# A change to a kernel

A Trainium2 kernel in raw Bass. Each change is traced through the code before it is run; then its result is given, and at the end why.

## The inputs

From the reference program:

~~~python
D_MODEL = 1024
BATCH = 1
SEQ = 256
DEPTH = 2
CHUNK = 64
Q_BLOCK = 128
RMS_EPS = 1e-6
LN_EPS = 1e-5
ROPE_THETA = 500000.0
ROPE_FRACTION = 4
DIFF_HEADS = D_MODEL // 256
DIFF_HEAD_DIM = 64
DIFF_WIDTH = DIFF_HEADS * 2 * DIFF_HEAD_DIM
CONV_CHANNELS = D_MODEL - DIFF_WIDTH
CONV_WIDTH = 31
SSM_CHANNELS = D_MODEL // 4
SSM_GROUP = 16
SSM_GROUPS = SSM_CHANNELS // SSM_GROUP
SSM_STATE = 64
DT_MIN = 1e-3
DT_MAX = 1e-1
MLA_V_DIM = 128
MLA_HEADS = (D_MODEL - SSM_CHANNELS) // MLA_V_DIM
MLA_NOPE_DIM = 128
MLA_ROPE_DIM = 64
MLA_Q_RANK = D_MODEL // 4
MLA_KV_RANK = D_MODEL // 8
MLA_ROPE_THETA = 10000.0
D_FF = -(-8 * D_MODEL // (3 * 256)) * 256
EVEN_IN = 3 * DIFF_WIDTH + 2 * CONV_CHANNELS
ODD_IN = SSM_CHANNELS + MLA_Q_RANK + MLA_KV_RANK + MLA_ROPE_DIM
GRID_W = 64
CTX_LEN = 256
HEAD_DIM = 64
NA_HEADS = 8
NA_WIN_H = 8
NA_WIN_W = 16
GQA_Q_HEADS = 8
GQA_KV_HEADS = 2
GQA_REP = GQA_Q_HEADS // GQA_KV_HEADS
NA_WIDTH = NA_HEADS * HEAD_DIM
EPS = 1e-6
def setup_inputs(seed=0):
    out = dict(first_inputs(seed))
    for name, value in second_inputs(seed + 1).items():
        if name != "x":
            out[name + "_2"] = value
    return out
def setup_inputs(seed=0):
    import zlib
    import numpy as np
    out = dict(_drawn_inputs(seed))
    spreads = {}
    factors = {'l0_mix_post': 2.814,
     'l0_subln': 3.302,
     'l0_conv_ln_g': 3.852,
     'l0_conv_ln_b': 3.678,
     'l0_ffn_pre': 3.1,
     'l0_ffn_post': 4.4,
     'l1_mix_pre': 4.204,
     'l1_mix_post': 5.059,
     'l1_a_re': 8.0,
     'l1_a_im': 2.829,
     'l1_log_dt': 3.027,
     'l1_b_re': 4.218,
     'l1_b_im': 3.778,
     'l1_c_re': 3.853,
     'l1_c_im': 4.103,
     'l1_b_glu': 8.0,
     'l1_q_norm': 8.0,
     'l1_kv_norm': 5.542,
     'l1_ffn_pre': 4.02,
     'l1_ffn_post': 6.093,
     'b_mod_2': 5.56,
     'norm1_2': 8.0,
     'na_rpb_2': 8.0,
     'q_gain_2': 8.0,
     'k_gain_2': 8.0,
     'norm2_2': 5.361,
     'final_norm_2': 2.82}
    for name, (base, spread) in spreads.items():
        noise = np.random.default_rng([zlib.crc32(name.encode()), seed]).standard_normal(out[name].shape)
        drawn = base * np.exp(spread * noise) if base else spread * noise
        out[name] = __import__('jax').numpy.asarray(drawn.astype(out[name].dtype))
    for name, factor in factors.items():
        out[name] = (out[name] * factor).astype(out[name].dtype)
    return out
~~~

## The kernel

This version passes the check below. Parts that the changes do not touch are left out, as marked.

~~~python
from contextlib import ExitStack
import numpy as np
import concourse.bass as bass
from concourse import mybir
F32 = mybir.dt.float32
F32R = mybir.dt.float32r
I32 = mybir.dt.int32
ALU = mybir.AluOpType
ACT = mybir.ActivationFunctionType
AX_X = mybir.AxisListType.X
P = 128
D = 1024
SEQ = 256
TT = SEQ // P
KD = D // P
FF = -(-8 * D // (3 * 256)) * 256
HALF = 1024
RING = 6
LINE = 24
# ... lines 20 to 27 stand in the diff
NEG = -1.0e30
DH, DHEADS, DW = 64, D // 256, D // 2
CONV_C, CONV_W, CONV_T = D // 2, 31, (D // 2) // P
SSM_C, SSM_T, SSM_J = D // 4, (D // 4) // P, 8
MH, MN, MR, MV = 6, 128, 64, 128
HD, NAH, GQH, GKV = 64, 8, 8, 2
RPB_R, RPB_C = 15, 31
CTX, XS = 0, 1
ARENA = 18560
VEC = [("l0_mix_pre", 8), ("l0_ffn_pre", 8), ("l1_mix_pre", 8), ("l1_ffn_pre", 8), ("norm1_0", 8), ("norm1_1", 8),
       ("norm2_0", 8), ("norm2_1", 8), ("q_norm", 2), ("kv_norm", 1), ("dw_w", CONV_T * CONV_W), ("dw_b", CONV_T),
       ("ln_g", CONV_T), ("ln_b", CONV_T), ("b_glu", SSM_T), ("d_skip", SSM_T), ("a_re", SSM_J), ("a_im", SSM_J),
       ("log_dt", SSM_J), ("b_mod", 96), ("c", 16)]
ROW = [("subln", 128), ("lq1", 64), ("lk1", 64), ("lq2", 64), ("lk2", 64), ("q_gain_0", 64), ("k_gain_0", 64),
       ("q_gain_1", 64), ("k_gain_1", 64)]
CON = [("ident", 128), ("colmask", 64), ("cos_a", 16), ("sin_a", 16),
       ("cos_d", 64), ("sin_d", 64), ("cos_x", 64), ("sin_x", 64), ("modsum", 48), ("count", 16)]
def columns(table):
    at, out = 0, {}
    for name, n in table:
        out[name] = (at, at + n)
        at += n
    return out, at
VCOL, NV = columns(VEC)
RCOL, NR = columns(ROW)
CCOL, NC = columns(CON)
def constants():
    f = np.float32
    c = np.zeros((P, NC), f)
    def put(name, a):
        c[:, CCOL[name][0]:CCOL[name][1]] = np.asarray(a, f).reshape(P, -1)
    put("ident", np.eye(P))
    w, u = np.arange(P)[:, None] % 64, np.arange(64)[None, :]
    start = np.clip(w - 8, 0, 48)
    put("colmask", np.where((u >= start) & (u < start + 16), 0.0, NEG))
    strip, half = np.arange(P)[:, None] // 32, np.arange(48)[None, :] // 24
    put("modsum", (np.arange(P)[:, None] % 32 == np.arange(48)[None, :] % 24) & (strip % 2 == half))
    put("count", np.broadcast_to(np.arange(16), (P, 16)))
    def tokens(a):
        return a.reshape(TT, P, -1).transpose(1, 0, 2)
    def angles(rot, theta):
        inv = f(theta) ** (-np.arange(0, rot, 2, dtype=f) / f(rot))
        return np.arange(SEQ, dtype=f)[:, None] * inv[None, :]
    for name, a in (("a", angles(16, 500000.0)), ("d", angles(64, 10000.0))):
        put("cos_" + name, tokens(np.cos(a)))
        put("sin_" + name, tokens(np.sin(a)))
    inv = f(10000.0) ** (-np.arange(0, 32, 2, dtype=f) / f(32))
    t = np.arange(SEQ)
    a = np.concatenate([(t // 64).astype(f)[:, None] * inv, (t % 64).astype(f)[:, None] * inv], -1)
    put("cos_x", tokens(np.cos(a)))
    put("sin_x", tokens(np.sin(a)))
    return c
def lay_out(x):
    f = np.float32
    def cols(a):
        return np.asarray(a, f).reshape(-1, P).T
    v = {n: cols(x[n]) for n in ("l0_mix_pre", "l0_ffn_pre", "l1_mix_pre", "l1_ffn_pre")}
    for l in range(2):
        v[f"norm1_{l}"], v[f"norm2_{l}"] = cols(x["norm1_2"][l]), cols(x["norm2_2"][l])
# ... lines 87 to 108 left out
    return {
# ... lines 110 to 115 left out
        "x": np.asarray(x["x"]).reshape(SEQ, D), "ctx": np.asarray(x["ctx_2"]).reshape(SEQ, D),
# ... lines 117 to 124 left out
class Plan:
# ... lines 126 to 133 left out
            self.pair_no += (pair - self.pair_no) % 3
        self.first_pair[name] = self.pair_no
        self.pair_no += len(widths)
        self.first[name] = self.count
        tiles, col, rows = [], 0, w.shape[0] // P
        for n, width in enumerate(widths):
            col = at[n] if at else col
            tiles.append((col, width, []))
            col += width
        groups = k_groups or [range(half * rows // halves, (half + 1) * rows // halves) for half in range(halves)]
        for ks in groups:
            for n, (col, width, parts) in enumerate(tiles):
                step = min(rows, {512: 2, 256: 4, 192: 4, 384: 2}[width])
                for k in ks[::step]:
                    self.source[self.count] = (w, k, step, col, width)
                    parts.append((self.count, k, step))
                    self.count += 1
                    if n in modulated:
                        self.modulation_chunk(*modulated[n])
        self.tiles[name] = tiles
        self.tile_no[name] = self.evacuated
        self.evacuated += len(tiles)
    def ffn(self, name, gate, up, down):
        self.order.append(name)
        self.first[name] = self.count
        self.source[name] = (gate, up, down)
        self.count += FF_CH
    def modulation(self, name, l, w, n):
        self.order.append(name)
        self.first[name] = self.count
        for _ in range(n):
            self.modulation_chunk(l, w)
    def modulation_chunk(self, l, w):
        tile, part = divmod(self.mod_taken[l], KD // 2)
        self.source[self.count] = (w, 2 * part, 2, 512 * tile, 512)
        self.whole.append(self.count)
        self.mod_taken[l] += 1
        self.count += 1
        self.mod_end[l] = self.count
    def split(self, end):
        return end - sum(j < end for j in self.whole)
    def end(self, name):
        at = self.order.index(name) + 1
        return self.first[self.order[at]] if at < len(self.order) else self.count
def build(nc, a, out):
    plan = Plan()
    w_in2, w_mod = a["w_in_2"], a["w_mod_2"]
    plan.gemm("in0", a["l0_w_in"], [512] * 5, at=[1536, 2048, 0, 512, 1024],
              modulated={n: (0, w_mod[0]) for n in range(1, 5)})
    for name, n in (("mod0_scores", 1), ("mod0_rows", 2), ("mod0_turned", 1), ("mod0_values", 2), ("mod0_outputs", 2)):
        plan.modulation(name, 0, w_mod[0], n)
    plan.gemm("out0", a["l0_w_out"], [512] * 2, halves=2)
    plan.modulation("mod0_norm", 0, w_mod[0], 4)
    plan.ffn("ffn0", a["l0_w_gate"], a["l0_w_up"], a["l0_w_down"])
    plan.modulation("mod1_in", 1, w_mod[1], 4)
    plan.gemm("in1", a["l1_w_in"], [512, 192])
    plan.modulation("mod1_lat", 1, w_mod[1], 3)
    each = {n: (1, w_mod[1]) for n in range(3)}
    plan.gemm("uq", a["l1_w_uq"], [384] * 3, modulated=each)
# ... lines 193 to 199 stand in the diff
    plan.ffn("ffn1", a["l1_w_gate"], a["l1_w_up"], a["l1_w_down"])
    for s, l in ((CTX, 0), (XS, 0), (CTX, 1), (XS, 1)):
        n = f"{'cx'[s]}{l}"
        if n == "c1":
            plan.gemm("in_c1", w_in2[l], [512, 512, 256], at=[512, 1024, 2048], pair=2)
            continue
        plan.gemm(f"in_{n}", w_in2[l], [512, 256] + [512] * 7,
                  at=[1536, 2048, 0, 512, 1024, 2304, 2816, 3328, 3840], pair=2)
        plan.gemm(f"pa_{n}", a["w_pa_2"][l], [512] * 2, pair=2)
        plan.gemm(f"pb_{n}", a["w_pb_2"][l], [512] * 2)
        plan.gemm(f"o_{n}", a["w_o_2"][l], [512] * 2)
        f_in = a["w_ffn_in_2"][l]
        plan.ffn(f"ffn_{n}", f_in[:, 0:FF], f_in[:, FF:2 * FF], a["w_ffn_out_2"][l])
    FFNS = [n for n in plan.order if n.startswith("ffn")]
    split_at, n_split = {}, 0
    for n, pairs in (("mix0", 4), ("out0", 4), ("ffn0", 4), ("mix1", 4), ("lat1", 2), ("out1", 1), ("ffn1", 4),
                     ("mix_c0", 4), ("y_c0", 4), ("m_c0", 4), ("ffn_c0", 4), ("mix_x0", 4), ("y_x0", 4), ("m_x0", 4),
                     ("ffn_x0", 4), ("mix_c1", 4), ("mix_x1", 4), ("y_x1", 4), ("m_x1", 4), ("ffn_x1", 4)):
        split_at[n] = n_split
        n_split += pairs
    NORMS = ["mix0", "ffn0", "mix1", "ffn1", "mix_c0", "ffn_c0", "mix_x0", "ffn_x0", "mix_c1", "mix_x1", "ffn_x1"]
    norm_no = {n: i for i, n in enumerate(NORMS)}
    RES = ["out0", "ffn0", "out1", "ffn1", "o_c0", "ffn_c0", "o_x0", "ffn_x0", "o_x1", "ffn_x1"]
    res_no = {n: i for i, n in enumerate(RES)}
    GATED = RES[4:]
    gate_no = {n: i for i, n in enumerate(GATED)}
    AHEAD = {"mix_c0": "ffn1", "mix_x0": "ffn_c0", "mix_c1": "ffn_x0"}
    EARLY = [*AHEAD, "mix_x1"]
    UNDIVIDED = {"mix0": None, "ffn0": "out0", "mix1": "ffn0", "ffn1": "out1"}
    SPREAD = ["ffn_c0", "ffn_x0", "ffn_x1"]
    col_no = {n: i for i, n in enumerate([*UNDIVIDED, *SPREAD])}
    early_no = {n: i for i, n in enumerate(EARLY)}
    x_half_at = {n: TT * i for i, n in enumerate(RES[0:4])}
    late_no = {n: i for i, n in enumerate(LATE_MOD)}
    FIRST_LOWS = 4
    POOL_STATES = 3
    STEPS, PRELUDE, LEAD = NAH + GQH, 5, 2
    FAR_TURNS = {5: ((), (4, 5)), 6: ((6,), ())}
    ATTN = {"mla": 2 * MH, "c0": 2 * (NAH + GQH), "x0": 2 * (NAH + GQH), "x1": 2 * (NAH + GQH)}
    unit_at, n_units = {}, 0
    for n, u in ATTN.items():
        unit_at[n] = n_units
        n_units += u
    head_at = {n: u // 2 for n, u in unit_at.items()}
    y_at = {"mla": 0, "c0": MH, "x0": MH + 8, "x1": MH + 16}
    qt_at = {"c0": 0, "x0": 7, "c1": 14, "x1": 17}
    with ExitStack() as stack:
        def sb(name, shape, dt=F32, st=stack):
            return st.enter_context(nc.sbuf_tensor(name, shape, dt))
        def sem(name):
            return stack.enter_context(nc.semaphore(name))
        ones, avg = sb("ones", [P, P]), sb("avg", [P, P])
        con = sb("con", [P, NC])
        vec = sb("vec", [P, NV])
        row = sb("row", [P, NR])
        mod = sb("mod", [P, 2, 4, 12, 2])
        small = sb("small", [P, 400])
        rdiag = sb("rdiag", [P, TT, P])
        sb("line", [P, LINE])
# ... lines 259 to 262 left out
        X = sb("X", [P, TT, D])
        Y = sb("Y", [P, TT, D])
        xh = sb("xh", [P, KD, SEQ], F32R)
        xl = sb("xl", [P, KD, SEQ], F32R)
        xf = sb("xf", [P, 2, 512])
        gain = sb("gain", [P, D])
# ... lines 269 to 273 left out
        extra = sb("extra", [P, TT * D])
# ... lines 275 to 304 left out
        ptmp = view("l0", SSM_J, SEQ, at=KEEP + 4096)
        angle, sin_half, sin_n, cos_n = (bt[0].rearrange("p a b -> p (a b)")[:, 256 * i:256 * i + 256]
                                         .rearrange("p (j n) -> p j n", j=SSM_J) for i in range(4))
        turns_f = bt[1].rearrange("p a b -> p (a b)")[:, 0:256].rearrange("p (j n) -> p j n", j=SSM_J)
        turns_i = bt[1].rearrange("p a b -> p (a b)")[:, 256:512].rearrange("p (j n) -> p j n", j=SSM_J).bitcast(I32)
        diagonal = [tap_ring[:, i, :] for i in range(16)] + [Y[:, 0, P * i:P * i + P] for i in range(8)] +\
                   [Y[:, 1, P * i:P * i + P] for i in range(8)]
        PE_TAPS = 2 * CONV_W
        used["ff1"] = KEEP + 2 * SSM_J * P
        sg1, h1 = view("ff1", TT, GU_W), view("ff1", TT, GU_W)
        late_raw = {"ffn1": view("ff1", KD, SEQ, at=KEEP + 3456)}
        sums = view("ff1", MOD_BLOCKS, 2, SEQ)
        late_sums = {"ffn1": [sums[:, d] for d in range(MOD_BLOCKS)]}
        used["l1"] = KEEP
        cz = [view("l1", SSM_J, P), view("l1", SSM_J, P)]
        proj_at = used["l1"]
        proj = view("l1", TT, 704)
        q1 = view("l1", TT, MH * (MN + MR))
        v1 = view("l1", TT, MH * MV)
        qnT, knT = view("l1", MH, SEQ), view("l1", MH, SEQ)
        qrT = view("l1", MH // 2, SEQ)
        krT = xf[:, 1, :].rearrange("p (two n) -> p two n", two=2)
        p1 = view("l1", 3, SEQ)
        uT1 = Y[:, :, MH * MN:]
        pT1 = view("l1", 2, 2, SEQ, at=proj_at)
        k1 = Y[:, :, 0:MH * MN]
        qr = xf[:, :, 0:384]
        key_strip = p1.rearrange("p a b -> p (a b)")[:, 2 * SEQ - 64:]
        spun = extra[:, TT * D - 512:]
        scanned = extra[:, TT * D - 1024:TT * D - 512]
        z_cos = extra[:, TT * D - 1536:TT * D - 1024]
        z_sin = view("l1", 512, at=ARENA - 512)
        yv, zv = z_cos, scanned
        wglu = Y[:, 0, 0:512].rearrange("p (k n) -> p k n", k=2)
        gates = view("b2", TT, 2 * D)
        qT, gqT = view("b2", 4, SEQ), view("b2", 4, SEQ)
        p2 = view("b2", 2, 512)
        pT_at = used["b2"]
        pT2 = view("b2", 2, 4, SEQ)
        bias_at = used["b2"]
        bias = view("b2", NAH, 6, 64)
        kT, vv = [None, None], [None, None]
        gkT, gv = [None, None], [None, None]
        for s in (CTX, XS):
            kT[s], vv[s] = view("b2", 4, SEQ), view("b2", TT, 512)
            gkT[s], gv[s] = view("b2", GKV, SEQ), view("b2", TT, P)
        kdup, rspread = xf[:, :, 0:2 * P], xf[:, :, 2 * P:]
        m2 = view("b2", TT, D, at=bias_at)
        early = gates[:, 0, :].rearrange("p (t d) -> p t d", t=TT)
        gain2 = gates[:, 1, 0:D]
        gst_c1 = view("b2", TT, (GQH + GKV) * HD, at=pT_at)
        gst = gates[:, :, 2 * D - (GQH + GKV) * HD:]
        p_slots = [p2[:, 0, :], p2[:, 1, :], gain[:, 0:512], gain[:, 512:]]
        O = Y.rearrange("p t d -> p (t d)")
        rope_x = O[:, TT * D - (GQH + GKV) * HD:]
        sg2, h2 = view("b2", TT, GU_W, at=pT_at), view("b2", TT, GU_W, at=pT_at + TT * GU_W)
        late_raw["ffn_c0"] = view("b2", KD, SEQ, at=2 * TT * D)
        late_sums["ffn_c0"] = [s.rearrange("p (s n) -> p s n", s=2) for s in
                               [p2[:, i, :] for i in range(2)] +
                               [view("b2", 512, at=pT_at + 2 * TT * GU_W + 512 * i) for i in range(2)] +
                               [Y[:, t, 512 * i:512 * i + 512] for t in range(TT) for i in range(2)] +
                               [xf[:, i, :] for i in range(2)]]
        bank = [stack.enter_context(nc.psum_tensor(f"bank{i}", [P, 512], F32)) for i in range(8)]
        scratch, modbank = bank[6], bank[7]
        qk_bank0 = [bank[4], bank[5], bank[0], bank[1]]
        b_bank = [bank[6], bank[0], bank[1], bank[6]]
        lat_bank, ut_bank, drive_bank, state_bank, mla_out = (bank[2], bank[5]), bank[0], [bank[6], bank[4]], bank[5], bank[3]
        accb = [[bank[0], bank[1]], [bank[2], bank[3]]]
        gub, gub0 = bank[4:6], bank[0:2]
        def C_(name):
            return con[:, CCOL[name][0]:CCOL[name][1]]
        def V_(name, k=None):
            s, e = VCOL[name]
            return vec[:, s:e] if k is None else vec[:, s + k:s + k + 1]
        def R_(name):
            return row[:, RCOL[name][0]:RCOL[name][1]]
        ident = C_("ident")
        def qk_banks(name, s):
            keys = [kT[s][:, 0:2, :], kT[s][:, 2:4, :]]
            if name == "c1":
                return list(zip(keys + [gkT[s]], (bank[6], bank[7], bank[6])))
            near = [(dst, bank[6 + b % 2]) for b, dst in enumerate((qT[:, 0:2, :], qT[:, 2:4, :], *keys))]
            return near + [(dst, bank[7]) for dst in (gqT[:, 0:2, :], gqT[:, 2:4, :], gkT[s])]
        def unit_bank(u):
            return bank[(u + 2) % 4]
        def words(t):
            return t.bitcast(F32)
        took = [0]
        def scalars(n):
            took[0] += n
            assert took[0] <= 400
            return small[:, took[0] - n:took[0]]
        zero, eps6, eps5 = scalars(1), scalars(1), scalars(1)
        sumsq, std, rstd, sumsq4, spare = scalars(TT), scalars(TT), scalars(TT), scalars(4), scalars(1)
        back, back_q, root_bias = scalars(TT), scalars(TT), scalars(TT)
        nmax, rsum, rinv, rinv2 = scalars(4), scalars(4), scalars(4), scalars(8)
        rsum2 = scalars(8)
        mx0, sm0, rv0 = scalars(16), scalars(16), scalars(16)
        lamp, lam = scalars(2), scalars(1)
        osq, osd, ors = scalars(8), scalars(8), scalars(8)
        lsq, lsd, lrs = scalars(4), scalars(4), scalars(4)
        gsq, gsd, grs = scalars(20), scalars(20), scalars(20)
        nscale, csilu = scalars(8), scalars(16)
        dt, mag, th, th16, kf, cs, sn, fre, fim, t8a, t8b, den = (scalars(8) for _ in range(12))
        ki = scalars(8).bitcast(I32)
        fgain = arena[:, 0:D]
        con_in, vec_in, row_in, b_in, c_in, glu_in = (sem(n) for n in ("con_in", "vec_in", "row_in", "b_in", "c_in", "glu_in"))
        x_in, ctx_in, gain_in, fgain_in, bias_in = (sem(n) for n in ("x_in", "ctx_in", "gain_in", "fgain_in", "bias_in"))
        root_spread, norm_mid = sem("root_spread"), sem("norm_mid")
        out_stored, x_in1, ident_in, lo_first = sem("out_stored"), sem("x_in1"), sem("ident_in"), sem("lo_first")
        x_half, out_rows, acc_done = sem("x_half"), sem("out_rows"), sem("acc_done")
        tap_set, tap_used, tap_out = sem("tap_set"), sem("tap_used"), sem("tap_out")
        raw_loaded = [sem(f"raw_loaded{i}") for i in range(RING)]
        hi_ready, lo_ready, chunk_used = sem("hi_ready"), sem("lo_ready"), sem("chunk_used")
        const_set = sem("const_set")
        norm_ss, norm_std, norm_xn = sem("norm_ss"), sem("norm_std"), sem("norm_xn")
        norm_tr, norm_col, norm_xt, xt_split = sem("norm_tr"), sem("norm_col"), sem("norm_xt"), sem("xt_split")
        evac, o_rows, res_half = sem("evac"), sem("o_rows"), sem("res_half")
        y_half, res_ss, res_std, res_done = (sem(n) for n in ("y_half", "res_ss", "res_std", "res_done"))
        silu_ready, h_ready, hid_tr, hid_split = sem("silu_ready"), sem("h_ready"), sem("hid_tr"), sem("hid_split")
        dve_step, act_step = sem("dve_step"), sem("act_step")
        c_silu, c_set, disc_a, disc_v, b_bar, b_tr, b_ev = (sem(n) for n in ("c_silu", "c_set", "disc_a", "disc_v", "b_bar", "b_tr", "b_ev"))
        lam_p, lam_e = sem("lam_p"), sem("lam_e")
        mod_row, mod_tr, mod_ready = sem("mod_row"), sem("mod_tr"), sem("mod_ready")
        mod_loaded, mod_acc, mod_added = [sem("mod_loaded0"), sem("mod_loaded1")], sem("mod_acc"), sem("mod_added")
# ... lines 430 to 452 left out
        def turn_banks(name):
            if name == "ffn0":
                return bank[2:6]
            if name == "ffn1":
                return [bank[4], bank[5], bank[6], bank[2]]
            if name in AHEAD or name.startswith("ffn"):
# ... lines 459 to 471 left out
        def _(sp):
# ... lines 473 to 475 left out
            load_x(slice(0, D // 2), x_in)
# ... lines 477 to 504 left out
            def load_down(slot, down, r):
                for at in (0, D // 2):
                    sp.dma_start(raw[:, slot, at:at + D // 2], down[bass.ds(r, P), at:at + D // 2])\
                      .then_inc(raw_loaded[slot], 16)
            def load_ffn(name, between=None):
# ... lines 510 to 518 left out
                def load_mod(part, col):
                    k = slice(part * KD // 2, (part + 1) * KD // 2)
                    src = w_mod[LATE_MOD[name]][part * D // 2:(part + 1) * D // 2, bass.ds(col, SEQ)]
# ... lines 522 to 537 left out
                if name in LATE_MOD:
                    first_col = 512 * PE_MOD_TILES[LATE_MOD[name]]
# ... lines 540 to 557 left out
            for name in plan.order:
# ... lines 559 to 562 left out
                if name.startswith("ffn"):
                    load_ffn(name, load_ctx if name == "ffn1" else None)
                else:
                    for j in range(plan.first[name], plan.end(name)):
                        load(j)
                        if j == 1:
                            load_x(slice(D // 2, D), x_in1)
                        if j == 3:
                            sp.dma_start(con[:, P:], a["consts"][:, P:]).then_inc(con_in, 16)
                            sp.dma_start(row[:, :], a["rows"].broadcast_to([P, NR])).then_inc(row_in, 16)
                            sp.dma_start(gain[:, :], a["post"][0:1, :].broadcast_to([P, D])).then_inc(gain_in, 16)
            sp.wait_ge(xt_split, n_split)
            sp.dma_start(fgain, a["post"][4:5, :].broadcast_to([P, D])).then_inc(fgain_in, 16)
# ... lines 576 to 590 left out
        def _(pool):
# ... lines 592 to 617 left out
            for name in plan.order:
# ... lines 619 to 622 left out
                if name.startswith("ffn"):
# ... lines 624 to 641 left out
        def _(act):
# ... lines 643 to 654 left out
            def ahead(job):
# ... lines 656 to 666 left out
            def norm_roots(name, src, ready):
                n = norm_no[name]
                prepare_roots()
                for t in range(TT):
# ... lines 671 to 673 left out
                    nc.scalar.activation(xf.rearrange("p a b -> p (a b)"), src[:, t, :], ACT.Square,
                                         accum_out=sumsq[:, t:t + 1]).then_inc(norm_ss, 1)
                    act.wait_ge(norm_ss, TT * n + t + 1)
                    nc.scalar.activation(std[:, t:t + 1], sumsq[:, t:t + 1], ACT.Sqrt, scale=1.0 / D, bias=eps6)\
                      .then_inc(norm_std, 1)
            def gated_roots(name, src):
                n, g = norm_no[name], TT * (gate_no[name] // 2)
                flat = xf.rearrange("p a b -> p (a b)")
# ... lines 682 to 687 left out
                step(nc.scalar.activation(sumsq4[:, 2:4], sumsq4[:, 0:2], ACT.Identity, scale=1.0 / D, bias=eps6))
                hi_until(plan.first[name] + GU_CH + 1)
                settle()
                for t in range(TT):
# ... lines 692 to 695 left out
                    nc.scalar.activation(std[:, t:t + 1], sumsq[:, t:t + 1], ACT.Sqrt, scale=1.0 / D, bias=sumsq4[:, 2 + t:3 + t])\
# ... lines 697 to 714 left out
            def post_square(name, n, t, b):
# ... lines 716 to 718 left out
                nc.scalar.activation(xf[:, 0, :], b[:, :], ACT.Square, accum_out=sumsq4[:, 2 * n + t:2 * n + t + 1]).then_inc(res_ss, 1)
            def post_bias(name):
                act.wait_ge(res_ss, 4 * res_no[name] + TT)
                step(nc.scalar.activation(root_bias, sumsq4[:, 0:TT], ACT.Identity, scale=1.0 / D, bias=eps6))
                settle()
            def post_root(name, t):
                act.wait_ge(res_ss, 4 * res_no[name] + 3 + t)
                nc.scalar.activation(std[:, t:t + 1], sumsq4[:, TT + t:TT + t + 1], ACT.Sqrt, scale=1.0 / D, bias=root_bias[:, t:t + 1])\
                  .then_inc(res_std, 1)
            def load_gain(name, next_gain):
                act.wait_ge(y_half, 4 * res_no[name] + 4)
                act.dma_start(gain[:, :], a["post"][next_gain:next_gain + 1, :].broadcast_to([P, D])).then_inc(gain_in, 16)
# ... lines 731 to 764 left out
            def ffn(name, sg, pieces=(), ahead=lambda: None):
                f, j0 = FFNS.index(name), plan.first[name]
                hi_until(j0 + RING)
                hi_until(j0 + RING + GU_CH)
                if name in UNDIVIDED:
                    backs_ready(name)
                def silu(banks):
                    for t in range(TT):
                        nc.scalar.activation(sg[:, t, :], banks[t][:, 0:GU_W], ACT.Silu,
                                             scale=back[:, t:t + 1] if name in UNDIVIDED else 1.0).then_inc(silu_ready, 1)
                act.wait_ge(chunk_used, j0 + GU_CH)
                silu(gub0)
                j1 = j0 + RING + GU_CH
                act.wait_ge(h_ready, TT * (f * FF_STEPS + 1))
                def loop_step(j1, i):
                    def hi_in_loop(j):
                        s = j % RING
                        act.wait_ge(raw_loaded[s], i * 32 + 32 * (j // RING + 1))
                        act.wait_ge(chunk_used, i * RING + (j - RING + 1))
                        nc.scalar.activation(wh[:, s, :], raw[:, s, :], ACT.Copy).then_inc(hi_ready, 1)
                    for c in range(GU_CH):
                        hi_in_loop(j1 + c)
                    act.wait_ge(chunk_used, i * RING + (j1 + GU_CH - RING))
                    silu(gub)
                    for c in range(GU_CH, RING):
                        hi_in_loop(j1 + c)
                for n, piece in enumerate(pieces):
                    loop_step(j1 + n * RING, 0)
                    piece()
                peeled = len(pieces)
                with act.Fori(0, FF_STEPS - 2 - peeled) as i:
                    loop_step(j1 + peeled * RING, i)
                at[0] = j1 + (FF_STEPS - 2) * RING
                ahead()
                hi_until(j0 + FF_CH)
                act.wait_ge(chunk_used, j0 + FF_CH - 2 * DN_CH)
                silu(gub)
# ... lines 802 to 906 left out
            def undivided_norm(name, gains, next_gain, first):
                hi_until(first + (1 if name == "ffn1" else 2))
# ... lines 909 to 918 left out
            ffn("ffn0", sg1)
# ... lines 920 to 932 left out
            def evac_latent(i):
                act.wait_ge(lat_tr, i + 1)
                for k in ((0, 1), (2,))[i]:
                    nc.scalar.activation(xf[:, k // 2, 256 * (k % 2):256 * (k % 2) + 256],
# ... lines 937 to 1018 left out
            undivided_norm("ffn1", "l1_ffn_pre", 3, plan.first["ffn1"])
            ffn("ffn1", sg1, ahead=lambda: norm_roots("mix_c0", C, lambda t: act.wait_ge(ctx_in, 16)))
            hi_until(plan.end("ffn1") + RING - 2)
# ... lines 1022 to 1038 left out
            def evac_in(name, s):
                n = ("c0", "x0", "c1", "x1").index(name)
                act.wait_ge(g_sq, n + 1)
                nc.scalar.activation(gsd, gsq, ACT.Sqrt, scale=1.0 / HD, bias=eps6).then_inc(g_std, 1)
            def half_block(s, l, ahead=lambda: None):
# ... lines 1044 to 1055 left out
                if name == "c0":
                    act.wait_ge(xt_split, split_at["mix_c0"] + 4)
                    post_ffn("ffn1")
# ... lines 1059 to 1075 left out
                n = ("c0", "x0", "x1").index(name)
                u0 = unit_at[name]
                keys = SEQ if s == CTX else 2 * SEQ
                def exps(u):
# ... lines 1080 to 1083 left out
                    if u >= 8 and u % 4 == 0:
                        act.wait_ge(at_rinv, 2 * MH + 8 * ("c0", "x0", "x1").index(name) + u // 4 - 1)
# ... lines 1086 to 1108 left out
                for t in range(TT):
                    nc.scalar.activation(gates[:, t, :], gates[:, t, :], ACT.Sigmoid).then_inc(gate_sig, 1)
# ... lines 1111 to 1117 left out
                mod_norm(f"ffn_{name}", s, l, 3,
# ... lines 1119 to 1121 left out
                ffn(f"ffn_{name}", sg2, [lambda h=h: load_bias(("c0", "x0").index(name), slice(h, h + 2)) for h in range(0, NAH, 2)]
                    if name != "x1" else [], ahead)
                tail(f"ffn_{name}")
            half_block(CTX, 0, lambda: norm_roots("mix_x0", X, lambda t: residual_done("ffn1", t)))
            half_block(XS, 0, lambda: norm_roots("mix_c1", C, lambda t: residual_done("ffn_c0", t)))
# ... lines 1127 to 1129 left out
            def last_square(t, n):
# ... lines 1131 to 1134 left out
                nc.scalar.activation(xf[:, n, :], X[:, t, 512 * n:512 * n + 512], ACT.Square, accum_out=sumsq4[:, m:m + 1]).then_inc(fin_ss, 1)
# ... lines 1136 to 1141 left out
            for t in range(TT):
                last_square(t, 0)
                step(nc.scalar.activation(sumsq[:, t:t + 1], sumsq4[:, 2 * t:2 * t + 1], ACT.Identity, scale=1.0 / D, bias=eps6))
                settle()
                last_square(t, 1)
                nc.scalar.activation(std[:, t:t + 1], sumsq4[:, 2 * t + 1:2 * t + 2], ACT.Sqrt, scale=1.0 / D, bias=sumsq[:, t:t + 1])\
# ... lines 1148 to 1152 left out
        def _(dve):
# ... lines 1154 to 1257 left out
            def ffn(name, sg, h, meanwhile=None, ahead=None):
                f = FFNS.index(name)
                def hidden(banks, i=None):
                    at = lambda n: n * (f * FF_STEPS) if i is None else i * n + n * (f * FF_STEPS + 1)
                    for t in range(TT):
                        dve.wait_ge(silu_ready, at(TT) + (t + 1))
                        if name in UNDIVIDED:
                            v.scalar_tensor_tensor(out=h[:, t, :], in0=banks[t][:, GU_W:], scalar=back[:, t:t + 1], in1=sg[:, t, :],
                                                   op0=ALU.mult, op1=ALU.mult).then_inc(h_ready, 1)
                        else:
                            v.tensor_tensor(h[:, t, :], sg[:, t, :], banks[t][:, GU_W:], ALU.mult).then_inc(h_ready, 1)
                    dve.wait_ge(hid_tr, at(1) + 1)
                    src = scratch[:, :].rearrange("p (a b) -> p a b", a=DN_CH)
                    v.tensor_copy(hh[:, :, :], src).then_inc(hid_split, 1)
                    dve.wait_ge(hid_split, at(2) + 1)
                    v.tensor_tensor(hl[:, :, :], src, words(hh)[:, :, :], ALU.subtract).then_inc(hid_split, 1)
                hidden(gub0)
                if meanwhile:
                    for i in range(FF_STEPS - 1):
                        next(meanwhile, None)
                        if ahead and i == FF_STEPS - 2:
                            ahead()
                        hidden(gub, i)
                    return
                with dve.Fori(0, FF_STEPS - 2) as i:
                    hidden(gub, i)
                if ahead:
                    ahead()
                hidden(gub, FF_STEPS - 2)
# ... lines 1287 to 1539 left out
            def modulation(l):
                dve.wait_ge(chunk_used, plan.mod_end[l])
                v.tensor_copy(mod_rows, modbank[:, 0:SEQ]).then_inc(mod_row, 1)
                dve.wait_ge(mod_tr, l + 1)
                bm = V_("b_mod").rearrange("p (l c n) -> p l c n", l=2, c=4)[:, l]
                for c in range(4):
                    src = modbank[:, 24 * c:24 * c + 24].rearrange("p (n s) -> p n s", s=2)
                    n = slice(0, PE_MOD_TILES[l])
                    v.tensor_tensor(mod[:, l, c, n], src[:, n], spread(bm[:, c].unsqueeze(2), 12, 2)[:, n], ALU.add)\
                     .then_inc(mod_ready, 1)
                dve.wait_ge(mod_ready, 4 * l + 4)
            def mod_blocks(name):
                raw_mod, base = late_raw[name], late_no[name] * MOD_BLOCKS
                for d in range(MOD_BLOCKS):
                    at = 2 * KD * (base + d)
                    for k in range(KD):
                        if k % 4 == 0:
                            dve.wait_ge(mod_loaded[k // 4], 16 * (base + d + 1))
                        for s in range(2):
                            acc = modbank[:, SEQ * s:SEQ * s + SEQ]
                            dst = late_sums[name][d][:, s, :] if k == KD - 1 else acc
                            c = csilu[:, 2 * k + s:2 * k + s + 1]
                            if at + 2 * k + s > 1:
                                dve.wait_ge(mod_acc, at + 2 * k + s - 1)
                            if k == 0:
                                ins = v.tensor_scalar(dst, raw_mod[:, k, :], c, None, ALU.mult)
                            else:
                                ins = v.scalar_tensor_tensor(out=dst, in0=raw_mod[:, k, :], scalar=c, in1=acc, op0=ALU.mult, op1=ALU.add)
                            ins.then_inc(mod_acc, 1)
                    yield
            def rest_of_mod(name):
                l, no = LATE_MOD[name], late_no[name]
                dve.wait_ge(mod_added, no + 1)
                v.tensor_copy(mod_rows, modbank[:, 0:SEQ]).then_inc(mod_row, 1)
                dve.wait_ge(mod_tr, no + 3)
                bm = V_("b_mod").rearrange("p (l c n) -> p l c n", l=2, c=4)[:, l]
                n = slice(PE_MOD_TILES[l], 12)
                for c in range(4):
                    src = modbank[:, 24 * c:24 * c + 24].rearrange("p (n s) -> p n s", s=2)
                    v.tensor_tensor(mod[:, l, c, n], src[:, n], spread(bm[:, c].unsqueeze(2), 12, 2)[:, n], ALU.add)\
                     .then_inc(mod_ready, 1)
                dve.wait_ge(mod_ready, 4 * no + 12)
            post_gemm("out0", "ffn0", "l0_ffn_pre")
            modulation(0)
            ffn("ffn0", sg1, h1, state_tables())
# ... lines 1585 to 1606 left out
            split(0, 2, xf[:, 0, :], xt_split)
# ... lines 1608 to 1653 left out
            split(2, 1, xf[:, 1, 0:256], xt_split)
# ... lines 1655 to 1704 left out
            post_gemm("out1", "ffn1", "l1_ffn_pre")
            modulation(1)
# ... lines 1707 to 1742 left out
            def head_norm(name, s, l, first):
                n = ("c0", "x0", "c1", "x1").index(name)
# ... lines 1745 to 1803 left out
            def half_block(s, l, last_addition=lambda: None, ahead=None):
# ... lines 1805 to 1849 left out
                n = ("c0", "x0", "x1").index(name)
# ... lines 1851 to 1872 left out
                    v.tensor_copy(rspread[:, c % 2, :].rearrange("p (u d) -> p u d", d=HD),
                                  spread(rinv2[:, at:at + 4].unsqueeze(2), 4, HD)).then_inc(at_rinv, 1)
                def output(c):
                    dve.wait_ge(at_pv, head_at[name] + 2 * c + 2)
                    o = O[:, SEQ * c:SEQ * c + SEQ]
                    step(v.tensor_copy(o, bank[6][:, 0:SEQ]))
                    settle()
                    v.tensor_tensor(o, o, bank[6][:, SEQ:], ALU.mult).then_inc(at_y, 1)
                def y_split(pair):
                    dve.wait_ge(at_y, y_at[name] + 2 * pair + 2)
                    dve.wait_ge(chunk_used, plan.tiles[job][PRELUDE + 3][2][pair][0] + 1)
                    split(2 * pair, 2, O[:, 512 * pair:512 * pair + 512], xt_split)
                top(0)
                top(1)
                for i in range(STEPS):
                    if (LEAD + i) % 4 == 0:
                        g = (LEAD + i) // 4 - 1
                        take(job, PRELUDE + g, lambda t, p: v.tensor_copy(gates[:, t, 512 * g:512 * g + 512], p))
                    if i + 1 < STEPS:
                        top(2 * i + 2)
                        top(2 * i + 3)
                    if i >= 2 and i % 2 == 0:
                        output(i // 2 - 1)
                    if i % 2:
                        sums(i // 2)
                    if i >= STEPS - 4 and i != STEPS - 2:
                        y_split((i - STEPS + 5) // 2)
                    next(norm, None)
                output(STEPS // 2 - 1)
                y_split(3)
                dve.wait_ge(gate_sig, TT * (n + 1))
                def gated(branch, i):
                    to, at = ((m2, Y)[branch], D * branch + 512 * i)
                    take(f"{('pa', 'pb')[branch]}_{name}", i,
                         lambda t, p: v.tensor_tensor(to[:, t, 512 * i:512 * i + 512], p, gates[:, t, at:at + 512], ALU.mult))
                def mixed(i):
                    half = slice(512 * i, 512 * i + 512)
                    dve.wait_ge(evac, plan.tile_no[f"pb_{name}"] + i + 1)
                    settle()
                    for t in range(TT):
                        v.tensor_tensor(m2[:, t, half], m2[:, t, half], Y[:, t, half], ALU.add).then_inc(m_ready, 1)
                def m_split(pair):
                    dve.wait_ge(m_ev, 4 * n + pair + 1)
                    k = slice(2 * pair, 2 * pair + 2)
                    src = turn_banks(f"m_{name}")[pair][:, :].rearrange("p (a b) -> p a b", a=2)
                    v.tensor_tensor(xl[:, k, :], src, words(xh)[:, k, :], ALU.subtract).then_inc(xt_split, 1)
                gated(0, 0)
                gated(0, 1)
                gated(1, 0)
                mixed(0)
                gated(1, 1)
                m_split(0)
                mixed(1)
                m_split(1)
                gate_spread(f"o_{name}", gain)
                norm_scale(s, l, 4)
                m_split(2)
                m_split(3)
                dst = (C, X)[s]
# ... lines 1932 to 1938 stand in the diff
            add = half_block(CTX, 0, lambda: post("ffn1", accb), lambda: early_norm(XS, 0))
            add = half_block(XS, 0, add, lambda: early_norm(CTX, 1))
            half_block(CTX, 1, add)
            half_block(XS, 1)
            def last_gated(t, n):
                half = slice(512 * n, 512 * n + 512)
                if (t, n) == (1, 1):
                    dve.wait_ge(chunk_used, plan.end("ffn_x1"))
                else:
                    dve.wait_ge(end_done, 2 * t + n + 1)
                step(v.tensor_tensor(accb[n][t][:, :], accb[n][t][:, :], gain2[:, half], ALU.mult))
            def last_addition(t, n):
                half = slice(512 * n, 512 * n + 512)
                v.tensor_tensor(X[:, t, half], accb[n][t][:, :], X[:, t, half], ALU.add).then_inc(fin_half, 1)
            def last_root(t):
                dve.wait_ge(fin_std, t + 1)
                v.reciprocal(rstd[:, t:t + 1], std[:, t:t + 1]).then_inc(fin_root, 1)
                dve.wait_ge(fin_root, t + 1)
            def last_rows(t, n):
                half = slice(512 * n, 512 * n + 512)
                v.scalar_tensor_tensor(out=Y[:, t, half], in0=X[:, t, half], scalar=rstd[:, t:t + 1], in1=fgain[:, half], op0=ALU.mult,
                                       op1=ALU.mult).then_inc(fin, 1)
            dve.wait_ge(gate_set, 2 * gate_no["ffn_x1"] + 2)
            for t in range(TT):
                last_gated(t, 0)
                last_gated(t, 1)
                if t == 1:
                    last_root(0)
                settle()
                last_addition(t, 0)
                last_addition(t, 1)
            dve.wait_ge(fgain_in, 16)
            dve.wait_ge(fin_half, 4)
            last_rows(0, 0)
            last_root(1)
            last_rows(1, 1)
        @block.tensor
        def _(pe):
            mm, tr = nc.tensor.matmul, nc.tensor.transpose
            def chunk_ready(j):
                pe.wait_ge(hi_ready, plan.split(j + 1))
                pe.wait_ge(lo_ready, plan.split(j + 1))
                if j < FIRST_LOWS:
                    pe.wait_ge(lo_first, j + 1)
            def product(dst, x_hi, x_lo, w_hi, w_lo, first, last):
                mm(dst, x_hi, w_hi, start=first, stop=False, skip_group_check=True)
                mm(dst, x_lo, w_hi, start=False, stop=False, skip_group_check=True)
                return mm(dst, x_hi, w_lo, start=False, stop=last, skip_group_check=True)
            def x_ready(name, pairs=4):
                pe.wait_ge(xt_split, split_at[name] + pairs)
            def tile_chunk(name, i, part, shift=0, rows_done=None):
                width, parts = plan.tiles[name][i][1:]
                j, k0, rows = parts[part]
                chunk_ready(j)
                s = j % RING
                by_row = [(r, t) for t in range(TT) for r in range(rows)]
                by_weight = [(r, t) for r in range(rows) for t in range(TT)]
                for r, t in by_row if rows_done else by_weight:
                    k = k0 + r
# ... lines 1998 to 2019 left out
            def mod_chunk(j):
# ... lines 2021 to 2024 left out
                for r in range(rows):
                    for half in range(2):
                        k, strip = k0 + r, 32 * (2 * r + half)
                        ins = mm(modbank[strip:strip + 32, 0:SEQ], cw[:, k, c],
                                 raw[:, j % RING, r * width + SEQ * half:r * width + SEQ * half + SEQ],
                                 start=n == 0 and k < 2, stop=n == PE_MOD_TILES[j >= plan.mod_end[0]] - 1 and k >= KD - 2,
# ... lines 2031 to 2035 left out
            def mod_add(name):
                tile0, no = PE_MOD_TILES[LATE_MOD[name]], late_no[name]
# ... lines 2038 to 2057 left out
            def rows_turn(name, pairs=range(4)):
                n = norm_no[name]
                rows = early if name in EARLY else C if name == "ffn_c0" else X
# ... lines 2061 to 2081 left out
                for pair in pairs:
                    if pair == 3 and AHEAD.get(name) in LATE_MOD:
# ... lines 2084 to 2087 left out
            def ffn(name, h, between=lambda: None, ahead=None):
# ... lines 2089 to 2131 left out
                def down(j, i=None, step=0, first=False, last=False):
                    more = 0 if i is None else i * RING
                    split_end = (0 if i is None else i * 2) + 2 * (f * FF_STEPS + step + 1)
                    if last:
# ... lines 2136 to 2151 left out
                        if name in LATE_MOD:
# ... lines 2153 to 2186 left out
                if name in LATE_MOD:
                    mod_add(name)
                if ahead:
                    rows_turn(ahead, (0, 1))
# ... lines 2191 to 2329 left out
            ffn("ffn0", h1, lambda: mod_turn(0))
# ... lines 2331 to 2441 left out
            for u in range(2 * MH):
                if u + 2 < 2 * MH:
                    mla_scores(u + 2)
                modulate(f"mod1_mla{u}")
# ... lines 2446 to 2475 left out
            ahead_of_norm("mod1_norm", "ffn1")
            ffn("ffn1", h1, lambda: mod_turn(1), "mix_c0")
# ... lines 2478 to 2491 left out
            def half_block(s, l, context_turn=None):
# ... lines 2493 to 2495 left out
                def qk_turn(b):
                    what, half = ([("k", 0), ("k", 1), ("gk", 0)] if name == "c1" else
                                  [("q", 0), ("q", 1), ("k", 0), ("k", 1), ("gq", 0), ("gq", 1), ("gk", 0)])[b]
                    if what in ("gq", "gk"):
                        pe.wait_ge(qkv_ready, ("c0", "x0", "c1", "x1").index(name) + 1)
# ... lines 2501 to 2567 left out
                def values(c):
# ... lines 2569 to 2572 left out
                    pe.wait_ge(at_rinv, 2 * MH + 8 * ("c0", "x0", "x1").index(name) + c + 1)
# ... lines 2574 to 2613 left out
                n = ("c0", "x0", "x1").index(name)
# ... lines 2615 to 2626 left out
                gate_rows(f"ffn_{name}", s, l, 5)
# ... lines 2628 to 2630 left out
                rows_turn(f"ffn_{name}", (0, 1))
                pe.wait_ge(gate_set, 2 * gate_no[f"ffn_{name}"] + 2)
                rows_turn(f"ffn_{name}", (2, 3))
                root_rows(f"ffn_{name}")
                ffn(f"ffn_{name}", h2, ahead={"c0": "mix_x0", "x0": "mix_c1"}.get(name))
# ... lines 2636 to 2638 left out
def kernel(**inputs):
# ... lines 2640 to 2645 left out
    out = nc.dram_tensor("out", (SEQ, D), F32, kind="ExternalOutput").ap()
    build(nc, drams, out)
    r = run_bass_kernel_spmd(nc, [{f"in_{n}": v for n, v in arrays.items()}], core_ids=[0])
    return r.results[0]["out"].reshape(1, SEQ, D)
~~~

## The check

Each version is built for the chip and then run in the instruction-level simulator with its race detector on. The run must end, and the outputs must be finite and agree with the reference within bounds. A version can fail by a data race, a semaphore race, a deadlock, NaN or inf, wrong values, a read of memory that it has not written, or a refusal by the build. The simulator fills memory that was never written with NaN and refuses most reads of bytes that still belong to an earlier tile. The race detector takes semaphore waits and drains, with what follows from them, as order. Queue order serves between TensorE's matmuls and transposes, except in the row-tile case below; on another engine it does not order a compute instruction's write after an earlier compute instruction's read, whatever the distance. It also counts as data races, when nothing orders them, two engines on one PSUM bank and 32-partition quadrant, reads included; two matmuls from different row tiles of one tiling mode into one bank and quadrant; and two Pool instructions in which different Q7 cores both read or both write the same 16 partitions, the cores being counted from each operand's start partition. A wait on an engine's compute instruction covers its earlier compute instructions. Most reads of SBUF or PSUM bytes last written under another tensor's name are refused, padding included.

## Change 1, to the kernel above

~~~diff
--- before.py
+++ after.py
@@ -20,8 +20,8 @@
 GU_W = 256
 FF_STEPS = FF // GU_W
 GU_CH = KD * 2 * GU_W // HALF
-PE_MOD_TILES = (7, 12)
-LATE_MOD = {"ffn1": 0}
+PE_MOD_TILES = (7, 7)
+LATE_MOD = {"ffn1": 0, "ffn_c0": 1}
 MOD_BLOCKS = 10
 DN_CH = GU_W // P
 FF_CH = FF_STEPS * (GU_CH + DN_CH)
@@ -193,7 +193,7 @@
     plan.gemm("ukv", a["l1_w_ukv"], [512] * 3, modulated=each)
     plan.modulation("mod1_rope", 1, w_mod[1], 3)
     for u in range(2 * MH):
-        plan.modulation(f"mod1_mla{u}", 1, w_mod[1], 2)
+        plan.modulation(f"mod1_mla{u}", 1, w_mod[1], u % 3 == 0)
     plan.gemm("out1", a["l1_w_out"], [512] * 2, pair=0, k_groups=[range(2, KD), range(0, 2)], modulated={0: each[0]})
     plan.modulation("mod1_norm", 1, w_mod[1], 4)
     assert plan.mod_taken == [4 * tiles for tiles in PE_MOD_TILES]
@@ -1932,7 +1932,11 @@
                 gate_spread(f"ffn_{name}", gain2)
                 gated_gemm(f"o_{name}", dst)
                 spread_norm(f"ffn_{name}", lambda k: mod[:, l, k % 4, 6 + k // 4, s:s + 1])
-                ffn(f"ffn_{name}", sg2, h2, ahead=ahead)
+                if name == "c0":
+                    ffn("ffn_c0", sg2, h2, mod_blocks("ffn_c0"), ahead)
+                    rest_of_mod("ffn_c0")
+                else:
+                    ffn(f"ffn_{name}", sg2, h2, ahead=ahead)
                 return lambda: gated_ffn(f"ffn_{name}", dst)
             ffn("ffn1", sg1, h1, mod_blocks("ffn1"), ahead=lambda: early_norm(CTX, 0))
             rest_of_mod("ffn1")
~~~

### Trace

1. Hunks in order.
 - Constants: `PE_MOD_TILES` for layer 1 goes 12 to 7, and `LATE_MOD` gains `"ffn_c0": 1`. This touches `plan.mod_taken`, `late_no`, `mod_loaded`, `mod_acc`, `mod_added`, `mod_row`, `mod_tr`, `mod_ready` and `modbank` (bank 7).
 - Plan: each `mod1_mla{u}` gets `u % 3 == 0` chunks instead of 2, which shifts later chunk numbers and ring slots.
 - Vector stream: `ffn_c0` runs with `mod_blocks("ffn_c0")`, then `rest_of_mod("ffn_c0")`. This uses `late_raw["ffn_c0"]` and ten `late_sums` buffers in `p2`, the arena, `Y` and `xf`.

2. Does the plan's assert hold? Layer 1 takes `mod1_in` 4 and `mod1_lat` 3. `uq` has 256 rows, so one part for each of three tiles: 3. `ukv` has one row block for each of three tiles: 3. `mod1_rope` gives 3, total 16. Units 0, 3, 6, 9 give 4, total 20. `out1` tile 0 has three parts for `range(2, KD)` and one for `range(0, 2)`: 24. `mod1_norm` makes 28 = 4·7. `for _ in range(n)` accepts a bool. Closed.

3. Are all columns covered? Matmul tiles 0 to 6 cover 3584 of 6144 columns. The remaining 2560 are 10 blocks of 256, and `MOD_BLOCKS = 10`. `first_col = 512 * PE_MOD_TILES[LATE_MOD[name]]` is 3584. `modulation(1)` writes `slice(0, 7)` and `rest_of_mod` writes `slice(7, 12)`. Closed.

4. Do zero-chunk names break the order? `plan.end(name)` returns the next name's `first`, so loops over them are empty. `FF_CH` is 11·6 = 66. The ring uses `j % RING` and `j // RING`, so shifted starts are accounted for in the printed loops.

5. Semaphore counts. `mod_ready`: 4 after layer 0, 8 after layer 1, 12 after `ffn1`, 16 after `ffn_c0`; the last wait is `4 * no + 12` = 16. `mod_tr` waits are 1, 2, 3, 4. `mod_loaded` for the first new block waits 16·11 = 176, and the last 320. `mod_acc` in block 0 has `at` = 160: k=0, s=0 waits 159, and ends at 176. Block 9 has `at` = 304 and ends at 320. In a middle trip, d=4, k=0, s=0 (`at` = 224) waits 223, covering instruction 222, the last reader of that accumulator half. Closed.

6. Are there ten destinations and ten trips? `late_sums["ffn_c0"]` has 2+2+4+2 = 10. With `FF_STEPS` = 11, `for i in range(FF_STEPS - 1)` calls `next` ten times. Block 9 precedes `ahead()` at i=9. A generator's final yield is enough, since the block's instructions are already emitted.

7. Addresses in words. `gates` is 0–4096; `qT` and `gqT` 4096–6144, exactly the 2048 words of raw. `p2` is 6144–7168, `sg2` 7168–7680, `h2` 7680–8192, two sums 8192–9216, `bias` from 9216. The four `load_bias` pieces therefore miss the sums. `early` and `gain2` lie in `gates`. No growth occurs.

8. Bank 7 during `ffn_c0`: `accb` is banks 0–3, `gub` 4–5, `scratch` 6, so these leave 7 to the Vector accumulator. Each instruction reads at most one PSUM tensor. The ahead turn's pair 3 meets the code `if pair == 3 and AHEAD.get(name) in LATE_MOD:`, now true for `mix_x0`; its wait is left out.

9. `xf`: blocks 8 and 9 go to `xf[:, i, :]`, while `norm_roots("mix_x0", ...)` squares into all of `xf`. Is that ordered? Scalar runs `ahead()` after its step 8, when Vector may still be at block 9 and TensorE has not read the sums. `residual_done("ffn1", t)` does not obviously order this. Lines 671–673, just before the square, are left out.
 Would a wait for `mod_added` there deadlock? Block 9 precedes the last `hidden`, so block 9 itself needs nothing from that Scalar tail. `mod_add(name)` stands before `rows_turn(ahead, (0, 1))`, with further lines left out after it; the final down products may stand there. As far as the printed lines show: Such a wait is thus possible, and its presence is undecided.

10. First use of late columns. `early_norm(XS, 0)` uses layer 0. `early_norm(CTX, 1)` comes in `ffn_x0`, after `rest_of_mod("ffn_c0")`. Layer 1's tile 7 is first named by `6 + k // 4` in `x1`. Closed.

11. `Y` and `p2`: `mixed` consumed `Y` before the feed-forward, and their next printed writers belong to `x0`, after `mod_add` in TensorE order. The raw load's guard over `qT` is in left-out lines keyed by `if name in LATE_MOD`.

12. Every count and size closes, and loader, adder and turn code are all keyed on `LATE_MOD`. The riskiest access is the `xf` reuse between sums 8–9 and the Scalar squares; no printed line closes it, and the left-out lines 671–673 must. No printed fault is certain. The forecast is a pass, with a data race on `xf` as the chief alternative.

Verdict before the run: it passes the check (chance of passing: 70 in 100).

### Result

The version failed with a data race.

~~~text
RaceCondition: Single-core race (core 0)
WRITE(xf) without proper synchronization with prior op WRITE(xf) which is DVE instruction #1098, but this WRITE is only synchronized with DVE instructions through #1083.
Prior Instruction I-7163 : DVE TensorScalarPtr wait:S[mod_acc]>=301 out=[dt.float32@xf_set:[[1024, 128], [1, 256]]] in=[dt.float32@arena_set+5888:[[18560, 128], [1, 256]], dt.float32@small_set+217:[[400, 128], [1, 1]], dt.float32@bank7_set:[[512, 128], [1, 256]]] op0=AluOpType.mult reverse0=False op1=AluOpType.add reverse1=False apply_transpose=False is_tensor_scalar_addr=False is_scalar_tensor_tensor=True is_tensor_tensor_scan=False negate_second_output=False  update:S[mod_acc]++1
Current Instruction I-3876 : ACT Activation wait:S[norm_ss]>=12 out=[dt.float32@xf_set:[[1024, 128], [1, 1024]], dt.float32@small_set+3:[[400, 128], [1, 1]]] in=[dt.float32@X_set:[[2048, 128], [1, 1024]], 0, 1, 0] func=ActivationFunctionType.Square  update:S[norm_ss]++1
~~~

## Trying a fix

Step 9 found this. `mod_acc` >= 301 is block 8, k=7, s=0 (288 + 14 - 1), writing `xf[:, 0, 0:256]`; the Activation is the Square over all of `xf`. Moving sums 8–9 to `gates[:, 1, D:]` avoids a `mod_added` wait whose order rests on left-out lines.

~~~diff
--- before.py
+++ after.py
@@ -364,5 +364,5 @@
                                [view("b2", 512, at=pT_at + 2 * TT * GU_W + 512 * i) for i in range(2)] +
                                [Y[:, t, 512 * i:512 * i + 512] for t in range(TT) for i in range(2)] +
-                               [xf[:, i, :] for i in range(2)]]
+                               [gates[:, 1, D + 512 * i:D + 512 * i + 512] for i in range(2)]]
         bank = [stack.enter_context(nc.psum_tensor(f"bank{i}", [P, 512], F32)) for i in range(8)]
         scratch, modbank = bank[6], bank[7]
~~~

Blocks 8 and 9 no longer touch `xf`, so the Square meets neither their writes nor the later TensorE reads. The new 1024 words lie beside `gain2` and after `early`; the gate products were consumed before `ffn_c0`, and Vector waits for `mod_added` before starting `x0`. No count changes. A left-out user of that half of `gates`, or an unchecked ordering of bank 7, `Y` or the raw loads, could still fail. Chance of passing: 73 in 100.

The patched version passed the check.

The run confirms that sums 8 and 9, once outside `xf`, leave no race that the check sees; the patched version was not run on a chip. The patch cures the fault: the early squares keep their overlap with the sums, and the change stays whole. It gives up the second half of `gates[:, 1, :]`, 1024 of the 4096 words of `gates` and so a quarter, not "that half of `gates`", during `ffn_c0`. The printed alias `gst` names 640 of these words too. That no left-out line uses any of them while the sums are live rested on a guess, which the passing check supports.

## Why change 1 failed

The deciding rule is the check's: two engines' writes to the same bytes need a semaphore path, and a place in each engine's own queue supplies none. In the earlier passing kernel `LATE_MOD` named only `ffn1`, whose sums lie in the arena, so no modulation sum was written through the `xf` entries of `late_sums["ffn_c0"]`. The Trainium skill's architecture overview calls unsynchronized concurrent access a real hazard, so a chip could lose a modulation sum; not run.

The trace in hindsight. Step 9 reached the pair and asked the right question, then let it go: "Such a wait is thus possible, and its presence is undecided." Step 12 then forecast a pass on a guard nobody had shown. Printed evidence leaned the other way. The change edits no line of the Scalar stream, and in the version before it `ffn1` kept its sums out of `xf`, so `norm_roots` had no evident reason to wait for `mod_added`. The ready callback passed for `mix_x0` is `residual_done("ffn1", t)`, which concerns an older residual. The last loop trip's `silu` waits on gate and up chunks. Its last two copies wait, through `chunk_used`, on down chunks whose operand Vector split in `hidden(gub, 7)`, before block 8. That agrees with the message: #1083 is the instruction just before block 8's first, #1084. Nothing printed carries block 8 to Scalar. Step 9 also named only block 9 as possibly unfinished on Vector; block 8 was not ordered before the squares either. The patched version shows that other words served. The recounts in steps 2, 3, 5, 6 and 7 hold.

To carry over. When a change activates a buffer table that was defined but unused, check every scratch entry in it against work that another engine runs ahead in the same phase. A callback waiting on an older job does not by itself order the new writes.
